# A change to a kernel

A Trainium2 kernel in raw Bass. Each change is traced through the code before it is run; then its result is given, and at the end why.

## The inputs

From the reference program:

~~~python
D_MODEL = 1024
BATCH = 1
SEQ = 512
DEPTH = 1
CTX_LEN = 256
GRID_W = 64
D_MIX = D_MODEL
D_CONV = D_MIX // 2
D_RWKV = D_MIX - D_CONV
RWKV_HEAD = 64
RWKV_HEADS = D_RWKV // RWKV_HEAD
W_LORA = 64
A_LORA = 64
G_LORA = 128
N_DIR = 2
D_FF = ((8 * D_MODEL // 3 + 127) // 128) * 128
PROJ = 3 * D_CONV + 3 * D_RWKV + W_LORA + A_LORA + G_LORA
RMS_EPS = 1e-6
GN_EPS = 64e-5
DECAY_SCALE = math.exp(-0.5)
MIX_WIDTH = D_MODEL
HG_HEADS = 4
HG_DK = 128
HG_DV = 128
HG_KEY_WIDTH = HG_HEADS * HG_DK
HG_VAL_WIDTH = HG_HEADS * HG_DV
HG_CHUNK = 64
ATT_HEADS = 8
ATT_KV_HEADS = 2
ATT_GROUP = ATT_HEADS // ATT_KV_HEADS
ATT_HD = 64
ATT_Q_WIDTH = ATT_HEADS * ATT_HD
ATT_KV_WIDTH = ATT_KV_HEADS * ATT_HD
WINDOW = 128
ATT_BLOCK = 128
HG_COLS = 2 * HG_KEY_WIDTH + 2 * HG_VAL_WIDTH
ATT_COLS = ATT_Q_WIDTH + 2 * ATT_KV_WIDTH
IN_COLS = HG_COLS + ATT_COLS
D_FF_2 = 2816
CONV_W = 3
EPS = 1e-6
_drawn_inputs = setup_inputs
def setup_inputs(seed=0):
    out = dict(first_inputs(seed))
    for name, value in second_inputs(seed + 1).items():
        if name != "x":
            out[name + "_2"] = value
    return out
def setup_inputs(seed=0):
    import zlib
    import numpy as np
    out = dict(_drawn_inputs(seed))
    spreads = {}
    factors = {'ctx': 3.706,
     'c_ctx': 8.0,
     'rw_w_up': 3.573,
     'rw_k_k': 8.0,
     'rw_k_a': 5.677,
     'rw_ln_g': 3.886,
     'rw_ln_b': 8.0,
     'ffn_conv_b': 8.0,
     'b_attn_2': 3.978,
     'hg_norm_w_2': 5.973,
     'sinks_2': 8.0,
     'norm_ffn_w_2': 3.902,
     'conv_b_2': 5.795,
     'final_norm_w_2': 2.865}
    for name, (base, spread) in spreads.items():
        noise = np.random.default_rng([zlib.crc32(name.encode()), seed]).standard_normal(out[name].shape)
        drawn = base * np.exp(spread * noise) if base else spread * noise
        out[name] = __import__('jax').numpy.asarray(drawn.astype(out[name].dtype))
    for name, factor in factors.items():
        out[name] = (out[name] * factor).astype(out[name].dtype)
    return out
~~~

## The kernel

This version passes the check below. Parts that the changes do not touch are left out, as marked.

~~~python
from contextlib import ExitStack
import numpy as np
import concourse.bass as bass
from concourse import mybir
F32 = mybir.dt.float32
F32R = mybir.dt.float32r
U32 = mybir.dt.uint32
ALU = mybir.AluOpType
ACT = mybir.ActivationFunctionType
AX = mybir.AxisListType
P = 128
D = 1024
KB = D // P
TX = 512
TC = 256
# ... lines 16 to 25 left out
L = 64
NJ = 4
NCC, NCX = TC // L, TX // L
NC = NCC + NCX
# ... lines 30 to 48 left out
for _name, _w in (("ident", P), ("ones", P), ("headones", P), ("sel", 4), ("sums", 2), ("maskw", 2 * (LEVELS - 1) * 32),
# ... lines 50 to 56 left out
def constants():
# ... lines 58 to 61 left out
    def both(a):
        return np.concatenate([a, a])
    put("ident", np.eye(P))
# ... lines 65 to 80 left out
        before, upto = (t < s, t <= s) if d == 0 else (t > s, t >= s)
        masknr.append(np.concatenate([np.where(before, -1.0, 0.0), upto], 1))
        maskkr.append(np.concatenate([before, upto], 1))
    for name, a in (("maskw", maskw), ("masky1", masky1), ("masknr", masknr), ("maskkr", maskkr)):
        put(name, both(np.stack(a, 1)))
# ... lines 86 to 131 left out
def two_blocks(nc, xT, ctxT, vec, con, band, w8, w11, lora, gup, outT):
    with ExitStack() as ctx:
# ... lines 134 to 136 left out
        def sem(*names):
            for name in names:
                s[name] = ctx.enter_context(nc.semaphore(name))
        banks = [ctx.enter_context(nc.psum_tensor(f"bank{b}", [P, 512], F32)) for b in range(8)]
# ... lines 141 to 144 left out
        mod = sb("mod", [P, 6 * KB, 2])
# ... lines 146 to 167 left out
        w_down = [overlay(f"w_down{c}", a, F32R, 2, HALF, P) for c, a in enumerate((at_ffn + n_ffn, at_w))]
# ... lines 169 to 171 left out
        def pieces(name, *at):
            return [overlay(f"{name}{c}", a, F32R, 2, KB, P) for c, a in enumerate(at)]
# ... lines 174 to 181 left out
        w_out = pieces("w_out", 0, at_kk)
# ... lines 183 to 189 left out
        w_of = {"W_IN": w_in, "W_INB": w_in, "W_INC": w_in, "W_OUT": w_out, "UP1": w_up, "W_IN2": w_in2,
                "W_OUT2": w_out2, "UP2": w_up}
        arena = sb("arena", [P, NARENA])
        class Area:
            def __init__(self, at=0, of=None):
                self.at, self.of = at, arena if of is None else of
            def take(self, *shape):
# ... lines 197 to 201 left out
                return a.rearrange(f"p ({names}) -> p {names}",
                                   **{f"d{i}": n for i, n in enumerate(shape)}) if len(shape) > 1 else a
        def vcol(name, *shape):
# ... lines 205 to 209 left out
            return a.rearrange(f"p ({names}) -> p {names}", **{f"d{i}": n for i, n in enumerate(shape)})
        def kcol(name, *shape):
# ... lines 212 to 216 left out
            return a.rearrange(f"p ({names}) -> p {names}", **{f"d{i}": n for i, n in enumerate(shape)})
        def spread(a, *shape):
            return a.unsqueeze(len(a.shape)).broadcast_to([P, *shape])
        ident, ones, headones = kcol("ident"), kcol("ones"), kcol("headones")
# ... lines 221 to 237 left out
        kT, vT, lowT = kv[:, 0:4], kv[:, 4:8], kv[:, 8]
# ... lines 239 to 244 left out
        ada_row = Area(2 * KB * P).take(4, 4 * P)
        gates = Area(staged).take(2, 2, NC, NJ, L)
        at_scan = staged + 4 * NC * NJ * L
# ... lines 248 to 253 left out
        v_tok = xa.take(NC, NJ, L)
# ... lines 255 to 257 left out
        class Scan:
            def __init__(self):
                self.S = AS.take(2, NJ, HD)
# ... lines 261 to 263 left out
            def rest(self, d):
                A = AS if d else AV
                self.ktrt = A.take(3, NJ, 2 * L)
                self.nr, self.kr = (A.take(2, NJ, 2 * L) for _ in range(2))
                self.cum = A.take(NJ, L)
                self.bh, self.kh, self.X, self.Y, self.gu = (AS.take(NJ, L) for _ in range(5))
                self.w = AS.take(NJ, 32)
                self.tok = AS.take(2, NJ, L)
                self.plast = AS.take(3, NJ)
        scans = [Scan(), Scan()]
        assert AS.at <= at_up
        for d, sc in enumerate(scans):
# ... lines 276 to 289 left out
        qh, kh, vv, g2, aq = (A5.take(4, TX) for _ in range(5))
# ... lines 291 to 315 left out
        def keys_of(i):
            return slice(0 if i else HC, 2 * HC)
        sem("x_in", "ctx_in", "vec_in", "con_in", "con_in2", "lora_in", "ada_in0", "ada_in1", "ada_in2", "slot_in0", "slot_in1")
        sem("product", "taken")
        sem("silu_c", "ada_row", "ada_turned", "mod", "squares", "square_sum", "mean_sq", "root", "root_mm", "sq_acc", "normed")
        sem("w_hi", "w_lo", "h_f", "h_hi", "act_hi", "act_lo")
        sem("silu_pad", "head_sq", "head_sum", "head_rec", "head_root", "low_tanh", "conv_ready", "presets", "rkr",
            "z_mm", "gate", "pre_mm", "pre_out")
        sem("y_mean", "y_centred", "y_root_mm", "g_sig", "gate_mm", "mixed")
        per_scan = ("cum", "pe", "einv", "kt", "rt", "bh", "kd", "kh", "nr_mm", "nr", "kr_mm", "kr", "tok_mm", "tok",
# ... lines 326 to 331 stand in the diff
            "h_o_mm", "h_o", "h_r_mm", "h_n")
        sem("a_s_mm", "a_ds", "a_p", "a_es", "a_pn", "a_v_mm", "a_v", "a_t_mm", "a_t", "a_o_mm", "a_o")
        sem("mix2", "out")
        sem("dve_step", "act_step", "pool_step")
        class Steps:
            def __init__(self, eng, name):
                self.eng, self.sem, self.n, self.per, self.i = eng, s[name], 0, 0, 0
            def do(self, ins):
                ins.then_inc(self.sem, 1)
                self.n += 1
            def last(self, but=0):
                self.eng.wait_ge(self.sem, self.n - but + self.per * self.i)
# ... lines 344 to 353 left out
        def place(d, n):
            if n < NCC:
                return n * L if d == 0 else TC - L - n * L
            return TC + (n - NCC) * L if d == 0 else TT - L - (n - NCC) * L
        def side(a, l, e):
            return a.rearrange("p (b e s) -> p b e s", e=2, s=1 << l - 1)[:, :, e, :]
# ... lines 360 to 365 stand in the diff
        st = rstd_c[:, 0:8]
        sums_a = [banks[4 + b][:, 0:1] for b in range(4)]
        sums_b = [banks[2][:, 0:1], banks[3][:, 0:1], banks[0][:, 0:1], banks[2][:, 1:2]]
        rr = rstd[:, :]
        FIRST = SLOT["W_IN"]
        TAKEN_IN = 35
        block = ctx.enter_context(nc.Block())
        @block.sync
        def _(sp):
            def load(g, i, src, at, used):
                if used is not None:
                    sp.wait_ge(s[used[0]], used[1])
                if src is w8:
# ... lines 379 to 384 left out
            def load_stage(name, src, at, begun=0):
                g = SLOT[name]
                _, n, per = next(st for st in STAGES if st[0] == name)
                for u in range(begun, min(2, n)):
                    load(g + u, 0, src, at + u, FREED[g + u - 2] if g > FIRST else None)
                if n > 3:
                    with sp.Fori(1, n // 2) as i:
                        for u in range(2):
                            by, n0 = FREED[g + u]
                            step = FREED[g + u + 2][1] - n0
                            load(g + u, i, src, at + u, (by, n0 - step + step * i))
                if n > 2 and n % 2:
                    load(g, n // 2, src, at, FREED[g + n - 3])
# ... lines 398 to 421 left out
            for n, slot in enumerate((2, 3, 0, 1, 4, 5, 10, 8, 9, 6, 7)):
# ... lines 423 to 435 left out
        def _(pe):
# ... lines 437 to 443 left out
            def ada_sums(g):
                pe.wait_ge(s["ada_row"], g + 1)
                for m in range(2 * g, 2 * g + 2):
                    last = mm(banks[3][:, 2 * m:2 * m + 2], ada_row[:, m // 4, P * (m % 4):P * (m % 4) + P], quarters,
# ... lines 448 to 456 left out
            def blocks_summed(sums, src, first, last):
                for b, to in enumerate(sums):
                    ins = mm(to, src[:, P * b:P * b + P], ones[:, 0:1], start=first, stop=last)
# ... lines 460 to 466 left out
            def root_spread(bank, at):
                for b in range(4):
                    last = mm(bank[:, P * b:P * b + P], st[:, at + b:at + b + 1].broadcast_to([P, P]), ident, start=True,
# ... lines 470 to 473 left out
            def split_product(out, w, n, hi, lo, k0, first, last, when=None):
                for k in range(n):
                    if when is not None:
                        pe.wait_ge(s[when[0]], when[1] + k + 1)
                    for m, (a, b) in enumerate(((0, lo), (1, hi), (0, hi))):
# ... lines 479 to 481 left out
            def paired_product(outs, ws, hi, lo, normed):
                for k in range(KB):
                    pe.wait_ge(s["normed"], normed + k + 1)
                    for out, w in zip(outs, ws):
                        for m, (a, b) in enumerate(((0, lo), (1, hi), (0, hi))):
# ... lines 487 to 490 left out
            def stage(name, prods, taken, normed=None, before_last=None, base=0, begun=False):
# ... lines 492 to 494 left out
                def body(i, u):
# ... lines 496 to 498 left out
                    if start and u == 0 and normed is not None:
# ... lines 500 to 502 left out
                        paired_product([banks[c][:, 0:t] for c, (_, _, t) in enumerate(prods)], w_of[name],
                                       *prods[0][1], normed)
                        return
                    for c, (blk, (hi, lo), t) in enumerate(prods):
# ... lines 507 to 571 left out
                ada_rows(ada_w[g], banks[4 + g % 4][:, 0:2 * P])
                if g > 0:
                    ada_sums(g - 1)
            ada_sums(7).then_inc(s["ada_turned"], 1)
            stage("W_IN", [(0, hx, TX), (1, hx, TX)], 0, normed=0)
            pe.wait_ge(s["taken"], 16)
            pe.wait_ge(s["normed"], 2 * KB)
# ... lines 579 to 584 stand in the diff
            def tiles(out, lhs, rhs):
# ... lines 586 to 591 stand in the diff
                    pe.wait_ge(s["pre_out"], j)
                for b in range(TT // P):
                    out = banks[7][:, P * b:P * b + P] if b < 2 else banks[6][:, P * (b - 2):P * (b - 2) + P]
                    for e, r in enumerate(HALVES):
                        last = mm(out[r], stat[:, b, 2 * j + e:2 * j + e + 1].broadcast_to([P, HD]), ident, start=True,
                                  stop=True)
                last.then_inc(s["pre_mm"], 1)
            def gate_terms(i):
                d, j = i // NJ, i % NJ
                w, a, c = banks[3 * (i % 2):3 * (i % 2) + 3]
                if i >= 2:
                    pe.wait_ge(s["gate"], i - 1)
                for k, (out, r) in enumerate(((w, HALVES[0]), (a, HALVES[1]))):
                    mm(out[:, :], up[r, d, k, j, :], lowT[r, TC:TT], start=True, stop=True)
                for k in range(2):
                    last = mm(c[:, TC * k:TC * k + TC], up[:, d, k, j, :], lowT[:, 0:TC], start=True, stop=True)
                last.then_inc(s["z_mm"], 1)
# ... lines 609 to 616 stand in the diff
                mm(banks[6 + j % 2][:, :], headones, rkr[:, j, :], start=True, stop=True).then_inc(s["pre_mm"], 1)
            pe.wait_ge(s["taken"], TAKEN_IN)
            pe.wait_ge(s["head_root"], 1)
            pe.wait_ge(s["lora_in"], 32)
            kk_spread(0)
            pe.wait_ge(s["low_tanh"], 1)
            gate_terms(0)
# ... lines 624 to 640 left out
            pe.wait_ge(s["pre_out"], 2 * NJ + NC // 2)
            pe.wait_ge(s["presets"], 8)
            def scores_b(q, d):
                sc, isx = scans[d], q >= NCC
                done("kt", d, q + 1)
                done("bh", d, q + 1)
                if isx:
                    done("rt", d, q - NCC + 1)
                done("nr", d, q)
                done("y_out", d, q - 2 - NCC + 1)
                if q > 0:
                    pe.wait_ge(s[("ada_row", "mod")[d]], (8, 1)[d] + min(q, 8))
                n = 2 * L if isx else L
                tiles(lambda j, r: bank[d][0][r, 2 * L * j:2 * L * j + n], lambda j, r: sc.bh[r, j, :],
                      lambda j, r: sc.ktrt[r, q % 3, j, 0:n]).then_inc(s[f"nr_mm{d}"], 1)
            def scores_k(q, d):
                sc = scans[d]
# ... lines 658 to 717 stand in the diff
                if l == 2:
                    done("nr", d, m + 1)
                    done("Y", d, 5 * m)
                tiles(lambda j, r: bank[d][2][r, 32 * j:32 * j + 32], lambda j, r: sc.nr[r, m % 2, j, 0:L],
                      lambda j, r: side(sc.X[r, j, :], l, d)).then_inc(s[f"nx_mm{d}"], 1)
            def dx(m, d, l):
                sc = scans[d]
# ... lines 725 to 730 left out
                if l < LEVELS:
                    last = tiles(lambda j, r: bank[d][2][r, 128 + 32 * j:160 + 32 * j], lambda j, r: turn[r, j, :],
                                 lambda j, r: sc.w[r, j, :])
                else:
                    last = tiles(lambda j, r: bank[d][2][r, 128 + 32 * j:160 + 32 * j], lambda j, r: sc.w6[r, j, :],
                                 lambda j, r: side(sc.Y[r, j, :], l, 1 - d))
                last.then_inc(s[f"dx_mm{d}"], 1)
            def ada_parts(n):
                done("nr", 0, n + 2)
# ... lines 740 to 748 left out
                                      tile_position=(0, 32 * q))
                    last.then_inc(s["product"], 1)
            def ada_select(n):
                pe.wait_ge(s["ada_row"], 8 + n + 2)
                done("nr", 1, n + 2)
                for u in range(2):
                    for c in range(2):
# ... lines 756 to 785 stand in the diff
                if ada:
                    ada_select(n)
                if inv:
# ... lines 789 to 801 stand in the diff
                    for d in both:
                        scores_b(q, d)
                if inv:
                    for d in both:
                        dx(m, d, 5)
                if prep:
                    scores_k(q, 0)
                if inv:
                    for d in both:
# ... lines 811 to 813 left out
                if inv:
                    for d in both:
                        dx(m, d, 6)
            for d in both:
# ... lines 818 to 831 left out
            for j in range(NJ):
                for b in range(4):
                    for e, r in enumerate(HALVES):
                        last = mm(banks[j][r, P * b:P * b + P], yst[:, b, j, e:e + 1].broadcast_to([P, HD]), ident,
# ... lines 836 to 852 left out
            last_block = slice(TX - P, TX)
# ... lines 854 to 869 left out
            def same_token():
                pe.wait_ge(s["taken"], 51 + 8)
                pe.wait_ge(s["keys_hg"], NH)
                k, q = flat2(kh), flat2(qh)
                for b in range(NHB):
                    for p in range(0, P, LOW):
                        at = slice(HC * b + p, HC * b + p + LOW)
# ... lines 877 to 879 left out
            def level_low(l):
# ... lines 881 to 884 left out
                for b in range(NHB):
                    for p in range(0, P, LOW):
                        at = slice(HC * b + p, HC * b + p + LOW)
# ... lines 888 to 907 left out
            def values_of(hd):
                pe.wait_ge(s["taken"], 51 + 8 + hd + 1)
                for n in range(NB):
                    last = nc.tensor.transpose(banks[4 + hd][:, HC * n:HC * n + HC], vv[:, hd, HC * n:HC * n + HC], ident)
                last.then_inc(s["h_v_mm"], 1)
            def attended_values():
                pe.wait_ge(s["taken"], 51 + 14)
                pe.wait_ge(s["h_v"], 1)
                for n in range(NB):
                    last = nc.tensor.transpose(banks[4][:, HC * n:HC * n + HC], av[:, HC * n:HC * n + HC], ident)
                last.then_inc(s["a_v_mm"], 1)
            def keys_turned(hd):
# ... lines 920 to 924 left out
                for n in range(NB):
                    last = nc.tensor.transpose(banks[2 + hd % 2][:, HC * n:HC * n + HC],
                                               Z[0][:, TX * hd + HC * n:TX * hd + HC * n + HC], ident)
                last.then_inc(s["h_k_mm"], 1)
            def state_terms2():
                pe.wait_ge(s["h_k"], NH)
                pe.wait_ge(s["h_v"], NH)
                for n in range(NB - 1):
                    for hd in range(NH):
                        at = slice(HC * n, HC * n + HC)
# ... lines 935 to 937 left out
            def outputs(hd):
# ... lines 939 to 943 left out
                for n in range(NB):
                    at = slice(HC * n, HC * n + HC)
# ... lines 946 to 957 left out
            def roots_spread(hd):
# ... lines 959 to 963 left out
                for n in range(NB):
                    q = NB * hd + n
                    last = mm(banks[hd % 2][:, HC * n:HC * n + HC], st2[:, q:q + 1].broadcast_to([P, P]), ident,
                              start=True, stop=True)
                last.then_inc(s["h_r_mm"], 1)
            def scores2(u):
# ... lines 970 to 980 left out
                for a in range(2):
                    for g, r in enumerate(HALVES):
# ... lines 983 to 986 left out
            def weights_turned(u):
# ... lines 988 to 993 left out
                for g in range(2):
                    for a in range(2):
                        for c in range(0 if u % NB else 1, 2):
                            last = nc.tensor.transpose(banks[2 + g][:, 2 * HC * a + HC * c:2 * HC * a + HC * c + HC],
                                                       pp[u % 4][:, g, a, HC * c:HC * c + HC], ident)
                last.then_inc(s["a_t_mm"], 1)
            def attended(u):
# ... lines 1001 to 1007 left out
                for a in range(2):
                    for c in range(first, 2):
                        for g, r in enumerate(HALVES):
# ... lines 1011 to 1013 left out
            def out2_begun(first, last):
                for n in range(first, last):
                    k = MIXED[n]
                    pe.wait_ge(s["normed"], 6 * KB + n + 1)
                    for c in range(2):
                        for m, (a, b) in enumerate(((0, mx_lo), (1, mx_hi), (0, mx_hi))):
# ... lines 1020 to 1103 left out
        def _(se):
# ... lines 1105 to 1109 left out
            def squares(src, to, after=None):
                for k in range(KB):
                    if after:
                        se.wait_ge(s[after[0]], after[1] + k + 1)
                    act_f(to[:, k, :], src[:, k, :], ACT.Square).then_inc(s["squares"], 1)
# ... lines 1115 to 1169 left out
            for g in range(8):
# ... lines 1171 to 1175 left out
                act_f(ada_row[:, g // 2, at:at + 2 * P], banks[4 + g % 4][:, 0:2 * P],
                      ACT.Copy).then_inc(s["ada_row"], 1)
# ... lines 1178 to 1237 left out
            def done(name, d, count):
                if count > 0:
                    se.wait_ge(s[f"{name}{d}"], count)
            def update_in(n, d, k):
                done("gu_mm", d, 2 * n + k + 1)
                act_f(scans[d].gu, four(bank[d][3], NJ * L * k, L), ACT.Copy,
                      scale=1.0 if k else -1.0).then_inc(s[f"gu{d}"], 1)
# ... lines 1245 to 1256 left out
            def tok_out(m, d):
                done("tok_mm", d, m + 1)
                done("ds_mm", d, m)
                act_f(scans[d].tok.rearrange("p k j f -> p (k j f)"), bank[d][1][:, :], ACT.Copy).then_inc(s[f"tok{d}"], 1)
# ... lines 1261 to 1264 left out
            def scores_out(q, d):
                done("nr_mm", d, q + 1)
                act_f(scans[d].nr[:, q % 2, :, 0:L], four(bank[d][0], 0, L, 2 * L), ACT.Copy,
                      scale=-1.0).then_inc(s[f"nr{d}"], 1)
            se.wait_ge(s["presets"], 8)
            for n in range(-2, NC):
# ... lines 1271 to 1277 left out
                if -1 <= n < 7:
                    se.wait_ge(s["product"], DONE[SLOT["ADA2"] + 2 * (n + 1) + 1])
                    act_f(ada_row2.rearrange("p u t -> p (u t)"), banks[0][:, 0:2 * P], ACT.Copy).then_inc(s["ada_row"], 1)
# ... lines 1281 to 1289 left out
            for d in range(2):
                se.wait_ge(s[f"y_mm{d}"], NCX)
# ... lines 1292 to 1414 left out
            def weights_out(u):
# ... lines 1416 to 1419 left out
                for g in range(2):
                    src = banks[2 + g][:, :].rearrange("p (a c t) -> p a c t", a=2, c=2)
# ... lines 1422 to 1431 left out
            def mixed_high(k, src, ready, count):
                se.wait_ge(s[ready], count)
                act_f(mx_hi[:, k, :], src, ACT.Copy).then_inc(s["h_hi"], 1)
# ... lines 1435 to 1535 left out
        def _(pool):
# ... lines 1537 to 1540 left out
            for d, sc in enumerate(scans):
                nc.gpsimd.memset(sc.S, 0.0).then_inc(s["presets"], 1)
# ... lines 1543 to 1547 left out
            def done(name, d, count):
                if count > 0:
                    pool.wait_ge(s[f"{name}{d}"], count)
# ... lines 1551 to 1615 left out
        def _(dve):
# ... lines 1617 to 1625 left out
            def token_means(to, sums, inc=None):
                norms[0] += 1
                dve.wait_ge(s["square_sum"], norms[0])
                for b, a in enumerate(sums):
# ... lines 1630 to 1634 left out
            def token_roots_twice():
# ... lines 1636 to 1640 left out
                for b, a in enumerate(sums_b):
# ... lines 1642 to 1648 left out
            def norm(to, src, r, gain):
                for k in range(KB):
                    V.scalar_tensor_tensor(to[:, k, :], src[:, k, :], gain[:, k:k + 1], r, ALU.mult,
# ... lines 1652 to 1658 left out
            def norm_split(gain, shift=None, to=hf, src=x, r=rstd[:, :], parts=(hf_hi, hf_lo)):
                for k in range(KB + 1):
                    if k < KB:
                        V.scalar_tensor_tensor(to[:, k, :], src[:, k, :], gain[:, k:k + 1], r, ALU.mult,
# ... lines 1663 to 1694 left out
            V.tensor_tensor(mod[:, 0:16, :], banks[3][:, 0:32].rearrange("p (m c) -> p m c", c=2),
                            spread(vcol("adab")[:, 0:16], 16, 2), ALU.add).then_inc(s["mod"], 1)
            dve.wait_ge(s["mod"], 1)
            for c in range(2):
                steps.do(V.scalar_tensor_tensor(gains[:, c, :], mod[:, 8:16, c], 1.0, vcol("n1"), ALU.add,
# ... lines 1700 to 1703 left out
            norm_split(gains[:, 0], mod[:, 0:8, 0], h, x, rstd[:, :], hx)
# ... lines 1705 to 1717 left out
            norm_split(gains[:, 1], mod[:, 0:8, 1], hc, ctx_sb, rstd_c[:, :], hc_)
# ... lines 1719 to 1760 left out
            for i in range(NC // 2):
                dve.wait_ge(s["pre_mm"], NJ + i + 1)
                V.tensor_copy(v_tok[:, 2 * i:2 * i + 2].rearrange("p c j f -> p (c j f)"),
                              banks[6 + i % 2][:, :]).then_inc(s["pre_out"], 1)
            for j in range(NJ):
                dve.wait_ge(s["pre_mm"], NJ + NC // 2 + j + 1)
                V.tensor_tensor(bonus[:, j, :], banks[6 + j % 2][:, :], vT[:, j, TC:TT],
                                ALU.mult).then_inc(s["pre_out"], 1)
            def done(name, d, count):
                if count > 0:
                    dve.wait_ge(s[f"{name}{d}"], count)
# ... lines 1772 to 1775 left out
            def running_sums(q, d):
                done("bh", d, q)
                done("kh", d, q)
                to, gate = flat(scans[d].cum), flat(gates[:, d, 0, place(d, q) // L])
# ... lines 1780 to 1782 left out
            def keys(q):
                for d, sc in enumerate(scans):
                    done("tok_mm", d, q)
                    steps.do(V.scalar_tensor_tensor(sc.kh, gates[:, d, 1, place(d, q) // L], -1.0,
                                                    spread(vcol("ka"), NJ, L), ALU.add, ALU.mult))
                steps.last()
                for d, sc in enumerate(scans):
                    at = place(d, q)
                    V.scalar_tensor_tensor(sc.kh, sc.kh, 1.0, kT[:, :, at:at + L], ALU.add,
                                           ALU.mult).then_inc(s[f"kd{d}"], 1)
            def w_out(m, d, l):
                sc = scans[d]
                done("nx_mm", d, 5 * m + l - 1)
                to = sc.w if l < LEVELS else sc.w6[:, :, 32 * d:32 * d + 32]
                V.tensor_tensor(to, four(bank[d][2], 0, 32), over(maskw[:, d, l - 2]), ALU.mult).then_inc(s[f"w{d}"], 1)
            def x_out(m, d, l):
                sc = scans[d]
                done("dx_mm", d, 5 * m + l - 1)
                add = bank[d][2][:, 128:256].rearrange("p (b t) -> p b t", t=1 << l - 1)
                early = sides(sc.X, l, d)
                V.tensor_tensor(early, add, early, ALU.add).then_inc(s[f"X{d}"], 1)
            def x_turned(m, d, l):
                sc = scans[d]
                done("X", d, 5 * m + l)
                if l == 2:
                    done("gu_mm", d, 2 * m)
                V.transpose(flat(sc.Y), flat(sc.X)).then_inc(s[f"Y{d}"], 1)
            def y_last(m, d):
                sc = scans[d]
# ... lines 1812 to 1815 left out
            def first_level(q, d):
                sc = scans[d]
                done("nr", d, q + 1)
                done("dx_mm", d, 5 * (q - 1) + 1)
                late = sc.Y1.rearrange("p j (b e) -> p j b e", e=2)[:, :, :, 1 - d]
                data = sc.nr[:, q % 2, :, 0:L].rearrange("p j (b e) -> p j b e", e=2)[:, :, :, 1 - d]
                V.copy_predicated(late, over(masky1[:, d]).bitcast(U32), data).then_inc(s[f"Y1{d}"], 1)
            def first_turned(q, d):
                sc = scans[d]
# ... lines 1825 to 1827 left out
            def scores_out(q, d, k):
                sc = scans[d]
                name = ("nr", "kr")[k]
                mask = (masknr, maskkr)[k][:, d]
                n = 2 * L if q >= NCC else L
                done(f"{name}_mm", d, q + 1)
                V.tensor_tensor((sc.nr, sc.kr)[k][:, q % 2, :, 0:n], four(bank[d][k], 0, n, 2 * L), over(mask[:, 0:n]),
                                ALU.mult).then_inc(s[f"{name}{d}"], 1)
            def state_out(n):
                for d, sc in enumerate(scans):
                    done("ds_mm", d, n + 1)
                    done("einv", d, n + 1)
                    steps.do(V.tensor_tensor(sc.S[:, (n + 1) % 2], four(bank[d][3], 0, L), sc.S[:, n % 2], ALU.add))
                    steps.last()
                    V.tensor_tensor(sc.S[:, (n + 1) % 2], sc.S[:, (n + 1) % 2], spread(sc.plast[:, n % 3, :], NJ, HD),
                                    ALU.mult).then_inc(s[f"S{d}"], 1)
            def second_result(n, d):
                done("y_mm", d, n - NCC + 1)
                done("y_out", 1 - d, NC - n)
                at = place(d, n) - TC
                y = y_sum[:, :, at:at + L]
                V.tensor_tensor(y, four(bank[d][0], 0, L), y, ALU.add).then_inc(s[f"y_out{d}"], 1)
            both = (0, 1)
            dve.wait_ge(s["gate"], 2 * NJ)
            dve.wait_ge(s["presets"], 8)
            for n in range(-2, NC):
                m, q = n + 1, n + 2
                inv, prep, ada = 0 <= m < NC, q < NC, -1 <= n < 7
                if inv:
                    for d in both:
                        w_out(m, d, 2)
                if prep:
                    for d in both:
                        running_sums(q, d)
                if inv:
                    for d in both:
                        x_out(m, d, 2)
                        x_turned(m, d, 2)
                if 0 <= n < NC - 1:
                    state_out(n)
                if inv:
                    for d in both:
                        w_out(m, d, 3)
                if prep:
                    keys(q)
                if ada:
                    at = 16 + 4 * (n + 1)
                    dve.wait_ge(s["ada_turned"], n + 3)
                    V.tensor_tensor(mod[:, at:at + 4, :], banks[4][:, 0:8].rearrange("p (m c) -> p m c", c=2),
                                    spread(vcol("adab")[:, at:at + 4], 4, 2), ALU.add).then_inc(s["mod"], 1)
                if inv:
# ... lines 1879 to 1893 stand in the diff
                    for d in both:
                        scores_out(q, d, 0)
                if inv:
                    for d in both:
                        x_out(m, d, 5)
                    for d in both:
                        x_turned(m, d, 5)
                if prep:
                    for d in both:
                        first_level(q, d)
                if inv:
                    for d in both:
                        w_out(m, d, 6)
                if prep:
                    for d in both:
                        first_turned(q, d)
                    scores_out(q, 0, 1)
                if inv:
                    for d in both:
# ... lines 1913 to 1940 left out
            def residual_tile(p0, p, m, bank, gate):
# ... lines 1942 to 1945 left out
                else:
                    V.scalar_tensor_tensor(xm, bank[:, :], mod[:, bass.ds(gate + m, 1), 0], xm, ALU.mult,
# ... lines 1948 to 1969 left out
            steps.do(V.scalar_tensor_tensor(gain2[:, :], mod[:, 4 * KB:5 * KB, 0], 1.0, vcol("n2"), ALU.add,
# ... lines 1971 to 1976 left out
            norm_split(gain2, mod[:, 3 * KB:4 * KB, 0], r=banks[4][:, :])
# ... lines 1978 to 2059 left out
            def forget(hd):
# ... lines 2061 to 2064 left out
                V.tensor_scalar(kh[:, hd, :], cum[:, hd, :], -1.0, 1.0, ALU.mult, ALU.add).then_inc(s["keys_hg"], 1)
# ... lines 2066 to 2084 left out
            def scale(l):
# ... lines 2086 to 2089 left out
                V.tensor_tensor(z[0], z[0], halves(flat2(kh), l)[0], ALU.mult).then_inc(s["h_z"], 1)
# ... lines 2091 to 2198 left out
            V.tensor_tensor(Z[0], Z[0], flat2(kh), ALU.mult).then_inc(s["h_z"], 1)
# ... lines 2200 to 2274 left out
    w8 = np.concatenate([ada[:16], _tiles(w_in), ada[16:], _tiles(g["w_out"][0]), _tiles(up1),
                         _tiles(w_in2), _tiles(w_out2), _tiles(up2)])
# ... lines 2277 to 2328 left out
~~~

## The check

Each version is built for the chip and then run in the instruction-level simulator with its race detector on. The run must end, and the outputs must be finite and agree with the reference within bounds. A version can fail by a data race, a semaphore race, a deadlock, NaN or inf, wrong values, a read of memory that it has not written, or a refusal by the build. The simulator fills memory that was never written with NaN and refuses most reads of bytes that still belong to an earlier tile. The race detector takes semaphore waits and drains, with what follows from them, as order. Queue order serves between TensorE's matmuls and transposes, except in the row-tile case below; on another engine it does not order a compute instruction's write after an earlier compute instruction's read, whatever the distance. It also counts as data races, when nothing orders them, two engines on one PSUM bank and 32-partition quadrant, reads included; two matmuls from different row tiles of one tiling mode into one bank and quadrant; and two Pool instructions in which different Q7 cores both read or both write the same 16 partitions, the cores being counted from each operand's start partition. A wait on an engine's compute instruction covers its earlier compute instructions. Most reads of SBUF or PSUM bytes last written under another tensor's name are refused, padding included.

## Change 1, to the kernel above

~~~diff
--- before.py
+++ after.py
@@ -326,6 +326,7 @@
                     "gu_mm", "gu", "ds_mm", "S", "y_mm", "y_out", "nx_mm", "w", "dx_mm", "X", "Y1", "Y")
         for d in range(2):
             sem(*(f"{n}{d}" for n in per_scan))
+        sem("state_half", "terms_half", "turned_half", "results_half")
         sem("pads_clean", "gate_in", "first_tap", "conv", "silu", "val_free")
         sem("masks_in", "lb", "forget", "cum_f", "cum_scan", "keys_hg", "g_silu", "pads2")
         sem("h_d", "h_e", "h_z", "h_mm", "h_s", "h_t", "h_ec", "h_qe", "h_v_mm", "h_v", "h_k_mm", "h_k", "h_ds", "h_S",
@@ -360,6 +361,7 @@
         def sides(a, l, e):
             return a.rearrange("p j (b e s) -> p (j b) e s", e=2, s=1 << l - 1)[:, :, e, :]
         HALVES = (slice(0, HD), slice(HD, P))
+        CROSSED = ((HALVES[0], HALVES[1]), (HALVES[1], HALVES[0]))
         bank = [banks[0:4], banks[4:8]]
         def four(b, at, w, of=None):
             return b[:, at:at + NJ * (of or w)].rearrange("p (j t) -> p j t", j=NJ)[:, :, 0:w]
@@ -579,6 +581,7 @@
             stage("W_INB", [(0, hx, TX), (1, hx, TX), (1, hc_, TC)], 16)
             pe.wait_ge(s["taken"], 19)
             stage("W_INC", [(0, hx, TX), (0, hc_, TC), (1, hx, TX), (1, hc_, TC)], 19, before_last=head_sums)
+            both = (0, 1)
             def done(name, d, count):
                 if count > 0:
                     pe.wait_ge(s[f"{name}{d}"], count)
@@ -586,6 +589,11 @@
                 for j in range(NJ):
                     for r in HALVES:
                         last = mm(out(j, r), lhs(j, r), rhs(j, r), start=True, stop=True)
+                return last
+            def crossed_tiles(out, lhs, rhs):
+                for j in range(NJ):
+                    for r, o in CROSSED:
+                        last = mm(out(j, o), lhs(j, r), rhs(j, r), start=True, stop=True)
                 return last
             def kk_spread(j):
                 if j:
@@ -609,8 +617,9 @@
             def values_turned(i):
                 pe.wait_ge(s["pre_out"], NJ + max(i - 1, 0))
                 for c in range(2):
-                    last = tiles(lambda j, r: banks[6 + i % 2][r, 4 * L * c + L * j:4 * L * c + L * j + L],
-                                 lambda j, r: vT[r, j, L * (2 * i + c):L * (2 * i + c) + L], lambda j, r: ident[r, r])
+                    last = crossed_tiles(lambda j, r: banks[6 + i % 2][r, 4 * L * c + L * j:4 * L * c + L * j + L],
+                                         lambda j, r: vT[r, j, L * (2 * i + c):L * (2 * i + c) + L],
+                                         lambda j, r: ident[r, r])
                 last.then_inc(s["pre_mm"], 1)
             def bonus_sum(j):
                 pe.wait_ge(s["pre_out"], NJ + NC // 2 + j - 1)
@@ -658,60 +667,102 @@
                 done("kh", d, q + 1)
                 done("tok", d, q)
                 n = 2 * L if q >= NCC else L
-                tiles(lambda j, r: bank[d][1][r, 2 * L * j:2 * L * j + n], lambda j, r: sc.kh[r, j, :],
-                      lambda j, r: sc.ktrt[r, q % 3, j, 0:n]).then_inc(s[f"kr_mm{d}"], 1)
-            def turned(m, d):
-                sc = scans[d]
-                done("kr", d, m + 1)
-                for k, src in enumerate((sc.bh, sc.kh)):
-                    last = tiles(lambda j, r: bank[d][1][r, NJ * L * k + L * j:NJ * L * k + L * j + L],
-                                 lambda j, r: src[r, j, :], lambda j, r: ident[r, r])
-                last.then_inc(s[f"tok_mm{d}"], 1)
-            def state_in(n, d):
-                sc = scans[d]
-                done("kr", d, n + 1)
-                done("S", d, n)
-                v_in = v_tok[:, place(d, n) // L]
+                crossed_tiles(lambda j, r: bank[d][1][r, 2 * L * j:2 * L * j + n], lambda j, r: sc.kh[r, j, :],
+                              lambda j, r: sc.ktrt[r, q % 3, j, 0:n]).then_inc(s[f"kr_mm{d}"], 1)
+            def turned(m, part):
+                if part == 0:
+                    for d in both:
+                        done("kr", d, m + 1)
+                else:
+                    pe.wait_ge(s["turned_half"], 2 * m + 2)
+                straight, across = part, 1 - part
                 for j in range(NJ):
-                    out = bank[d][3][:, L * j:L * j + L]
+                    at = L * j
                     for r in HALVES:
-                        mm(out[r], sc.ktrt[r, n % 3, j, 0:L], sc.S[r, n % 2, j, :], start=True, stop=False)
+                        a = mm(bank[straight][1][r, at:at + L], scans[straight].bh[r, j, :], ident[r, r], start=True,
+                               stop=True)
+                    at = NJ * L + L * j
+                    for r, o in CROSSED:
+                        b = mm(bank[across][1][o, at:at + L], scans[across].kh[r, j, :], ident[r, r], start=True,
+                               stop=True)
+                a.then_inc(s[f"tok_mm{straight}" if part else "turned_half"], 1)
+                b.then_inc(s[f"tok_mm{across}" if part else "turned_half"], 1)
+            def state_in(n, part):
+                if part == 0:
+                    for d in both:
+                        done("kr", d, n + 1)
+                        done("S", d, n)
+                else:
+                    pe.wait_ge(s["state_half"], 2 * n + 2)
+                straight, across = part, 1 - part
+                sc, other = scans[straight], scans[across]
+                v_in = v_tok[:, place(across, n) // L]
+                for j in range(NJ):
+                    at = slice(L * j, L * j + L)
                     for r in HALVES:
-                        last = mm(out[r], sc.kr[r, n % 2, j, 0:L], v_in[r, j, :], start=False, stop=True)
-                last.then_inc(s[f"gu_mm{d}"], 1)
+                        a = mm(bank[straight][3][r, at], sc.ktrt[r, n % 3, j, 0:L], sc.S[r, n % 2, j, :],
+                               start=part == 0 and j == 0, stop=part == 1 and j == NJ - 1)
+                    for r, o in CROSSED:
+                        b = mm(bank[across][3][o, at], other.kr[r, n % 2, j, 0:L], v_in[r, j, :],
+                               start=part == 0 and j == 0, stop=part == 1 and j == NJ - 1)
+                a.then_inc(s[f"gu_mm{straight}" if part else "state_half"], 1)
+                b.then_inc(s[f"gu_mm{across}" if part else "state_half"], 1)
             def updates(n, d):
                 sc = scans[d]
                 done("gu", d, 2 * n + 1)
                 done("Y", d, 5 * n + 5)
                 tiles(lambda j, r: bank[d][3][r, NJ * L + L * j:NJ * L + L * j + L], lambda j, r: sc.Y[r, j, :],
                       lambda j, r: sc.gu[r, j, :]).then_inc(s[f"gu_mm{d}"], 1)
-            def state_terms(n, d):
-                sc = scans[d]
-                done("gu", d, 2 * n + 2)
-                done("tok", d, n + 1)
-                v_in = v_tok[:, place(d, n) // L]
+            def state_terms(n, part):
+                if part == 0:
+                    for d in both:
+                        done("gu", d, 2 * n + 2)
+                        done("tok", d, n + 1)
+                else:
+                    pe.wait_ge(s["terms_half"], 2 * n + 2)
+                straight, across = part, 1 - part
+                sc, other = scans[straight], scans[across]
+                v_in = v_tok[:, place(across, n) // L]
                 for j in range(NJ):
-                    out = bank[d][3][:, L * j:L * j + L]
+                    at = slice(L * j, L * j + L)
                     for r in HALVES:
-                        mm(out[r], sc.tok[r, 0, j, :], sc.gu[r, j, :], start=True, stop=False)
+                        a = mm(bank[straight][3][r, at], sc.tok[r, 0, j, :], sc.gu[r, j, :],
+                               start=part == 0 and j == 0, stop=part == 1 and j == NJ - 1)
+                    for r, o in CROSSED:
+                        b = mm(bank[across][3][o, at], other.tok[r, 1, j, :], v_in[r, j, :],
+                               start=part == 0 and j == 0, stop=part == 1 and j == NJ - 1)
+                a.then_inc(s[f"ds_mm{straight}" if part else "terms_half"], 1)
+                b.then_inc(s[f"ds_mm{across}" if part else "terms_half"], 1)
+            def results(n, part):
+                at_half = 4 * (n - NCC) + 2 * part
+                if part == 0:
+                    for d in both:
+                        done("gu", d, 2 * n + 2)
+                        done("nr", d, min(n + 2, NC))
+                        pe.wait_ge(s[("ada_row", "mod")[d]], (8, 1)[d] + min(n + 2, 8))
+                else:
+                    pe.wait_ge(s["results_half"], at_half)
+                if part == 2:
+                    for d, sc in enumerate(scans):
+                        for j in range(NJ):
+                            for r in HALVES:
+                                last = mm(bank[d][0][r, L * j:L * j + L], sc.gu[r, j, :],
+                                          sc.nr[r, n % 2, j, L:2 * L], start=False, stop=j == NJ - 1)
+                        last.then_inc(s[f"y_mm{d}"], 1)
+                    return
+                straight, across = part, 1 - part
+                sc, other = scans[straight], scans[across]
+                v_in = v_tok[:, place(across, n) // L]
+                for j in range(NJ):
+                    at = slice(L * j, L * j + L)
                     for r in HALVES:
-                        last = mm(out[r], sc.tok[r, 1, j, :], v_in[r, j, :], start=False, stop=True)
-                last.then_inc(s[f"ds_mm{d}"], 1)
-            def results(n, d):
-                sc = scans[d]
-                done("gu", d, 2 * n + 2)
-                done("nr", d, min(n + 2, NC))
-                pe.wait_ge(s[("ada_row", "mod")[d]], (8, 1)[d] + min(n + 2, 8))
-                v_in = v_tok[:, place(d, n) // L]
-                for j in range(NJ):
-                    out = bank[d][0][:, L * j:L * j + L]
-                    for r in HALVES:
-                        mm(out[r], sc.S[r, n % 2, j, :], sc.ktrt[r, n % 3, j, L:2 * L], start=True, stop=False)
-                    for r in HALVES:
-                        mm(out[r], v_in[r, j, :], sc.kr[r, n % 2, j, L:2 * L], start=False, stop=False)
-                    for r in HALVES:
-                        last = mm(out[r], sc.gu[r, j, :], sc.nr[r, n % 2, j, L:2 * L], start=False, stop=True)
-                last.then_inc(s[f"y_mm{d}"], 1)
+                        a = mm(bank[straight][0][r, at], sc.S[r, n % 2, j, :], sc.ktrt[r, n % 3, j, L:2 * L],
+                               start=part == 0 and j == 0, stop=False)
+                    for r, o in CROSSED:
+                        b = mm(bank[across][0][o, at], v_in[r, j, :], other.kr[r, n % 2, j, L:2 * L],
+                               start=part == 0 and j == 0, stop=False)
+                a.then_inc(s["results_half"], 1)
+                b.then_inc(s["results_half"], 1)
             def nx(m, d, l):
                 sc = scans[d]
                 done("X", d, 5 * m + l - 1)
@@ -756,30 +807,32 @@
                         last = mm(banks[4][:, 4 * u + 2 * c:4 * u + 2 * c + 2], ada_row2[:, u, :], select[:, c, :],
                                   start=True, stop=True)
                 last.then_inc(s["ada_turned"], 1)
-            both = (0, 1)
             for n in range(-2, NC):
                 m, q = n + 1, n + 2
                 inv, prep, ada = 0 <= m < NC, q < NC, -1 <= n < 7
                 if n >= 0:
-                    for d in both:
-                        state_in(n, d)
+                    state_in(n, 0)
                 if inv:
                     for d in both:
                         nx(m, d, 2)
                 if n >= 0:
-                    for d in both:
-                        updates(n, d)
+                    state_in(n, 1)
                 if inv:
                     for d in both:
                         dx(m, d, 2)
                 if ada:
                     ada_parts(n)
+                if n >= 0:
+                    for d in both:
+                        updates(n, d)
+                if 0 <= m < NC - 1:
+                    turned(m, 0)
                 if 0 <= n < NC - 1:
-                    for d in both:
-                        state_terms(n, d)
+                    state_terms(n, 0)
                 if 0 <= m < NC - 1:
-                    for d in both:
-                        turned(m, d)
+                    turned(m, 1)
+                if 0 <= n < NC - 1:
+                    state_terms(n, 1)
                 if inv:
                     for d in both:
                         nx(m, d, 3)
@@ -789,13 +842,18 @@
                     for d in both:
                         dx(m, d, 3)
                 if n >= NCC:
-                    for d in both:
-                        results(n, d)
+                    results(n, 0)
                 if inv:
                     for d in both:
                         nx(m, d, 4)
+                if n >= NCC:
+                    results(n, 1)
+                if inv:
                     for d in both:
                         dx(m, d, 4)
+                if n >= NCC:
+                    results(n, 2)
+                if inv:
                     for d in both:
                         nx(m, d, 5)
                 if prep:
@@ -1879,15 +1937,16 @@
                     for d in both:
                         x_out(m, d, 3)
                         x_turned(m, d, 3)
+                if inv:
+                    for d in both:
+                        w_out(m, d, 4)
+                    for d in both:
+                        x_out(m, d, 4)
+                        x_turned(m, d, 4)
                 if n >= NCC + NCX // 2:
                     for d in both:
                         second_result(n, d)
                 if inv:
-                    for d in both:
-                        w_out(m, d, 4)
-                    for d in both:
-                        x_out(m, d, 4)
-                        x_turned(m, d, 4)
                     for d in both:
                         w_out(m, d, 5)
                 if prep and q >= NCC:
~~~

### Trace

**1. Hunks in order.**
- New semaphores `state_half`, `terms_half`, `turned_half`, `results_half`.
- New `CROSSED`: row half r paired with output half o.
- `both` moves up in the PE program; `crossed_tiles` is added.
- `values_turned` writes banks 6/7 crossed, which alters the halves of `v_tok`.
- `scores_k` writes `bank[d][1]` crossed, which alters the halves of `kr`.
- `turned`, `state_in`, `state_terms` and `results` now take a part and handle both scans. They touch banks [d][1], [d][3] and [d][0].
- PE loop: `updates` moves after `dx(2)` and `ada_parts`. The parts interleave with `nx`, `dx` and each other.
- DVE loop: `second_result` moves after level 4's `x_turned`.

**2. Do the crossed layouts agree?** `v_tok[o]` now holds the values of head half r. `kr[o]` holds that head's scores. In `state_in`, the crossed product takes `other.kr[r]` and `v_in[r]`, both of head half o, and writes `[o]`. The straight product puts head r in `[r]`, so both terms meet on the right half. `tok[:,1]` comes from `kh[r]` written to `[o]`, and `state_terms` pairs `other.tok[r, 1]` with `v_in[r]`, output `[o]`: consistent. In `results`, `v_in[r]` and `other.kr[r]` go to `[o]`, while S/ktrt and gu/nr stay straight. `tok[:,0]` is straight and pairs with straight `gu`. The masks are built by `both(...)`, the same on both halves, so masking crossed `kr` is right. `v_in` uses `place(across, n)`, the scan whose `kr` or `tok` is used. `bonus` reads `vT`, not `v_tok`.

**3. Row tiles in one bank and quadrant.** Part 0 of `state_in`: `banks[3]` gets row half r to half r; `banks[7]` gets r to o. Each quadrant of each bank sees one row tile. Part 1 reverses the roles, so the row tile changes, behind `pe.wait_ge(s["state_half"], 2 * n + 2)`. The increments sit on the last straight matmul and the last crossed one; matmuls complete in issue order, so both halves are covered. Counts: n=0 waits 2, n=5 waits 12, n=11 waits 24, with two increments per n. `terms_half` runs n=0..10, with waits 2..22. `turned_half` runs m=0..10, also 2..22. `results_half`: n=4 gives waits 2 and 4; n=7 gives 14 and 16; n=11 gives 30 and 32. Four increments per n come from parts 0 and 1, and part 2 returns before adding any. Each wait needs every increment so far.

**4. Row tile changes between different functions.** `bank[d][3]`: part 1 leaves scan 0's bank crossed, and `updates` writes straight behind `done("gu", d, 2 * n + 1)`, an ACT read of the finished `state_in`. `state_terms(n, 0)` crosses bank 7 behind `gu` 2n+2 for both scans. The next `state_in` waits S count n+1, behind `ds_mm`. `bank[d][1]`: crossed `scores_k` is followed by `turned` behind `kr` m+1 for both; the next `scores_k` waits `tok` q, and q = m+1. `bank[d][0]`: straight `scores_b`, then `results(n,0)` behind `nr`, with the ada users behind `ada_row` and `mod`. Banks 6/7: `values_turned` i=2 waits `pre_out` NJ+1, the evacuation of i=0. `bonus_sum(0)` waits NJ+5, covering i=4 in bank 6.

**5. Accumulation bits.** `start=part == 0 and j == 0` clears the whole 2 KiB bank over the quadrants written. The two r or o iterations at j=0 clear all four quadrants. At j=1..3 the bits are clear, so those columns are overwritten; part 1 finds them set and adds. Does another start fall inside an open group? Between the parts of `state_in` only `nx` writes, in `bank[d][2]`. Between the parts of `state_terms` comes `turned(m,1)`, in `bank[d][1]`. Between the parts of `results` come `nx(4)` and `dx(4)`, again bank [2]. `updates` starts with `start=True` in bank [3], but comes after `state_in` has been evacuated and before `state_terms`. `turned` never accumulates, so its starts clear nothing needed. Stops land on part 1 or part 2 at j=3 on both halves.

**6. Completion semaphores.** `tok_mm`, `ds_mm` and the first `gu_mm` each rise once per scan, in part 1: `a` for scan 1, `b` for scan 0. `tok_mm1` sits on scan 1's last `bh` matmul; its `kh` matmuls were in part 0, so it covers both. `tok_mm0` is on scan 0's last `kh`, after its `bh`. `gu_mm` keeps two per n, `state_in` before `updates`. `y_mm` is on the last part 2 matmul of each scan.

**7. Overwrites after the later reads.** `results(n)` reads later than before.
- `gu` is rewritten by `update_in(n+1, d, 0)` after `gu_mm` 2n+3, issued after part 2 of n.
- `nr` and `kr` slot n%2 is rewritten for q=n+2, after `scores_b`/`scores_k`, both behind `results(n,2)`.
- `ktrt` slot n%3 is rewritten for q=n+3. The printed lines omit its writer's waits, but its input `cum` comes from `running_sums` in DVE trip n+1, after `w_out(m,d,2)`. That waits an `nx_mm` issued after part 2 of n.
- S slot n%2 is rewritten by `state_out(n+1)`, behind `ds_mm` n+2.
- `tok` waits `ds_mm` m. `kh` waits `tok_mm` q.
- Y at level 2 waits `gu_mm` 2m, which is `updates(n)`, so moving that past `dx(2)` leaves the read protected.

**8. Can the new orders form a cycle?** DVE trip: `w_out` 2, sums, `x_out` 2, then `x_turned` 2 waits `updates`. PE issues `dx(2)` first, then `updates`, which needs `gu` from `state_in` and the old Y. Nothing after `x_turned` 2 is needed. Trip 9: PE issues `results` 0, `nx` 4, `results` 1, `dx` 4, `results` 2, `nx` 5, `scores_b`. DVE does level 4 first, then `second_result` waiting `y_mm`, then `w_out` 5. This explains the DVE move: at its old place it would have waited for part 2, which is behind `dx(4)`, which needs DVE's `w_out` 4. `scores_b` waits `y_out` of the same n, produced before `w_out` 5, so it ends. In trips 4..7 ACT reads the result; its exact place is left out. Printed level 3 and 4 waits on DVE need `nx_mm`, `dx_mm`, `X`, `tok_mm`, `ada_turned` and DVE's own steps, not a later ACT result.

**9. Last trip and bank 0.** At n=10 there is no `scores_b`. Does `results(11,0)` overwrite a result of n=10 still being read? `updates(11)` waits Y count 60, made by DVE's last step in trip 10, after `second_result(10)`. That wait orders the read. `second_result(11)` finds `inv` false around it and needs only `y_mm` 8.

**10. Legality.** A crossed output has operands on one 64-partition half and output starting at 0 or 64. Row tile follows input and column tile follows output, as the Trainium skill's TensorE page states for tile positions. No memory grows; four semaphores are added.

**11. Weighing.** No fault stands. The riskiest access is crossed accumulation into a bank just written by the other row tile. It closes with `pe.wait_ge(s["results_half"], at_half)` and its siblings. The remaining doubt lies in the omitted ACT order. The forecast is that this version ends and agrees with the reference.

Verdict before the run: it passes the check (chance of passing: 88 in 100).

### Result

The version passed the check. It also gave the right result on a Trainium2 chip.

## Why change 1 passed

A near version deadlocked:

~~~text
DeadlockException: Deadlock detected!
simulate(): machine quiescent with 60 timeline(s) still parked — deadlock:
  core 0 I-11178: parked on SemWait { wait: SyncWait { sync_type: semaphore, id: 150, ant_name: Some("pe0"), wait_mode: sem_ge_imm, wait_value: Some(5), wait_reg: None }, receive_overhead_ns: 35 }
  core 0 I-11794: parked on SemWait { wait: SyncWait { sync_type: semaphore, id: 171, ant_name: Some("dx_mm0"), wait_mode: sem_ge_imm, wait_value: Some(3), wait_reg: None }, receive_overhead_ns: 7 }
[cut]
~~~

From that version to this one (the hunks that bear on the fault; 3 others are left out):

~~~diff
--- before.py
+++ after.py
@@ -849,4 +849,5 @@
                 if n >= NCC:
                     results(n, 1)
+                if inv:
                     for d in both:
                         dx(m, d, 4)
@@ -1937,13 +1938,14 @@
                         x_out(m, d, 3)
                         x_turned(m, d, 3)
+                if inv:
+                    for d in both:
+                        w_out(m, d, 4)
+                    for d in both:
+                        x_out(m, d, 4)
+                        x_turned(m, d, 4)
                 if n >= NCC + NCX // 2:
                     for d in both:
                         second_result(n, d)
                 if inv:
-                    for d in both:
-                        w_out(m, d, 4)
-                    for d in both:
-                        x_out(m, d, 4)
-                        x_turned(m, d, 4)
                     for d in both:
                         w_out(m, d, 5)
~~~

The easiest break is the level 4 hand-over between TensorE and VectorE, because `results` now surrounds `dx(m, d, 4)`.

The passing version prints `if inv:` again before that call, so `dx(m, d, 4)` is issued in every trip with a valid m. In the near version it sat under `if n >= NCC`. With m=0 (n=-1) it was skipped, while VectorE's `x_out(0, 0, 4)` still waited for 5·0+4-1 = 3. The message shows exactly that wait: `dx_mm0`, value 3. Only levels 2 and 3 had incremented it. TensorE would then stop at `nx(0, d, 5)`, which needs X at 4, made by that `x_out`. The parked `pe0` wait for 5 is likely a consequence; its line is not printed.

The VectorE hunk closes a later cycle, not run alone. At n=8 `second_result` waits `y_mm` 5, from `results(8, 2)`, issued after `dx(m, d, 4)`, which likely needs the `w_out` 4 behind `second_result`; the waits of `dx` are left out.

The deciding rule comes from the code: a counted wait needs increments up to its count from instructions that do not depend on what comes behind the wait. Row tile changes between the parts of one stage stay ordered by `state_half`, `terms_half`, `turned_half` and `results_half`, and each group that accumulates over the parts starts only at part 0, j=0.

The trace in hindsight. The forecast was right. Step 8 decided it: it found the cycle that the `second_result` move avoids. For level 4 it traced trip 9 only and never checked the early trips, n below NCC=4, where the second `if inv:` matters; that is the place the message names.

Step 9 is false in "needs only `y_mm` 8": `second_result(11)` also waits `done("y_out", 1 - d, NC - n)`, a count of 1, met long before.

The other counts recompute, among them `results_half` 2 and 4, 14 and 16, 30 and 32, and Y 60. Step 8 left the place of the scalar engine's result read open, and step 9 placed Y 60 in `y_last`, whose body is left out. The pass settles both for the checker, and the chip gave the right result.

To carry over. When a stage is split and woven into a loop with several guards, list for each guard the first trip it admits, check that every counted wait on the other engine has as many increments as it counts by that trip, and then compare both engines' order in a late trip.
